# A change to a kernel

A Trainium2 kernel in raw Bass. Each change is traced through the code before it is run; then its result is given, and at the end why.

## The inputs

From the reference program:

~~~python
D_MODEL = 1024
BATCH = 1
SEQ = 512
DEPTH = 1
D_CONV = D_MODEL
CONV_A_WIDTH = 31
D_RNN = 1536
N_RNN_HEADS = 16
RNN_HEAD_DIM = D_RNN // N_RNN_HEADS
CONV_B_WIDTH = 4
LRU_C = 8.0
D_FF = 4 * D_MODEL
EPS = 1e-6
SPLITS = (D_CONV, D_CONV, D_RNN, D_RNN, D_MODEL, D_MODEL)
D_IN = sum(SPLITS)
DEPTH_2 = 2
N_A_LAYERS = DEPTH_2 // 2
N_B_LAYERS = DEPTH_2 - N_A_LAYERS
HGRN_EXPAND = 128
HGRN_HEADS = D_MODEL // HGRN_EXPAND
HGRN_DK = HGRN_EXPAND
HGRN_DV = D_MODEL // HGRN_HEADS
HGRN_CHUNK = 64
MLA_HEADS = 16
MLA_NOPE = 128
MLA_ROPE = 64
MLA_V = 128
MLA_Q_LORA = 256
MLA_KV_LORA = 256
ROPE_THETA = 10000.0
QBLOCK = 128
D_FF_2 = 4 * D_MODEL
_drawn_inputs = setup_inputs
def setup_inputs(seed=0):
    out = dict(first_inputs(seed))
    for name, value in second_inputs(seed + 1).items():
        if name != "x":
            out[name + "_2"] = value
    return out
def setup_inputs(seed=0):
    import zlib
    import numpy as np
    out = dict(_drawn_inputs(seed))
    spreads = {}
    factors = {'g_mix': 4.281,
     'conv_a_b': 2.858,
     'ln_g': 5.279,
     'ln_b': 6.024,
     'b_rg_a': 8.0,
     'b_rg_x': 8.0,
     'g_mlp': 2.754,
     'hgrn_norm_2': 3.411,
     'hgrn_g_norm_2': 4.615,
     'mla_norm_2': 8.0,
     'mla_q_norm_2': 8.0,
     'kv_in_norm_2': 8.0,
     'kv_norm_2': 8.0,
     'final_norm_2': 8.806,
     'mlp_norm_2': 3.877}
    for name, (base, spread) in spreads.items():
        noise = np.random.default_rng([zlib.crc32(name.encode()), seed]).standard_normal(out[name].shape)
        drawn = base * np.exp(spread * noise) if base else spread * noise
        out[name] = __import__('jax').numpy.asarray(drawn.astype(out[name].dtype))
    for name, factor in factors.items():
        out[name] = (out[name] * factor).astype(out[name].dtype)
    return out
~~~

## The kernel

This version passes the check below. Parts that the changes do not touch are left out, as marked.

~~~python
from contextlib import ExitStack
import numpy as np
import concourse.bass as bass
from concourse import mybir
P = 128
T = 512
TB = T // P
D = 1024
KD = D // P
D_RNN = 1536
RT = D_RNN // P
TAPS_A = 31
# ... lines 13 to 15 left out
NOPE, ROPE = 128, 64
# ... lines 17 to 19 left out
SCALE = float(NOPE + ROPE) ** -0.5
# ... lines 21 to 58 left out
FIRST = {}
_at = 0
for _name, _n in CHUNKS:
    FIRST[_name] = _at
# ... lines 63 to 68 left out
def build_program(nc, a, out):
    ctx = ExitStack()
    with ctx:
        top = [nc.sbuf_base + (-nc.sbuf_base) % 32]
        def place(name, shape, dt, at=None):
            size = int(np.prod(shape[1:])) * (1 if dt == U8 else 4)
            where = top[0] if at is None else at
            if at is None:
                top[0] += size + (-size) % 32
            return nc.alloc_sbuf_tensor_at(name, list(shape), dt, offset=where), where
        def sem(name):
            return ctx.enter_context(nc.semaphore(name))
        raw, _ = place("raw", [P, 2, 2048], F32)
        w_hi, _ = place("w_hi", [P, 2, 2048], F32R)
        w_lo, _ = place("w_lo", [P, 2, 2048], F32R)
        vec, _ = place("vec", [P, N_COLUMNS], F32)
        ident, _ = place("ident", [P, P], F32)
        ones, _ = place("ones", [P, P], F32)
        small, _ = place("small", [P, 128], F32)
        tmp, a_tmp = place("tmp", [P, 4, T], F32)
        rst, a_rst = place("rst", [P, 2, T], F32)
        X, _ = place("X", [P, KD, T], F32)
        XH, a_xh = place("XH", [P, KD, T], F32R)
        XL, _ = place("XL", [P, KD, T], F32R)
        S = top[0]
        TILE = T * 4
        x_tm, _ = place("x_tm", [P, TB, D], F32, S)
        CO, _ = place("CO", [P, KD, T], F32, S)
        MH, _ = place("MH", [P, KD, T], F32R, S)
        V, _ = place("V", [P, RT, T], F32, S + 8 * TILE)
        VGH, _ = place("VGH", [P, RT, T], F32R, S + 8 * TILE)
        G, _ = place("G", [P, RT, T], F32, S + 20 * TILE)
        VGL, _ = place("VGL", [P, RT, T], F32R, S + 20 * TILE)
        XBR_MORE = RT * 4 * 4
        XBR, _ = place("XBR", [P, RT, 4 + T], F32, S + 20 * TILE)
        SBG, _ = place("SBG", [P, KD, T], F32, S + 32 * TILE + XBR_MORE)
        ML, _ = place("ML", [P, KD, T], F32R, S + 32 * TILE + XBR_MORE)
        XHU, _ = place("XHU", [P, KD, T], F32R, S + 8 * TILE)
        XLU, _ = place("XLU", [P, KD, T], F32R, S + 32 * TILE + XBR_MORE)
        GA, _ = place("GA", [P, KD, T], F32, S + 40 * TILE + XBR_MORE)
        M, _ = place("M", [P, KD, T], F32, S + 40 * TILE + XBR_MORE)
        PAD = TAPS_A - 1
        UP, _ = place("UP", [P, 2, PAD + T], F32, a_tmp)
        VH, _ = place("VH", [P, 3, T], F32R, S + 32 * TILE + XBR_MORE)
        VL, _ = place("VL", [P, 3, T], F32R, S + 35 * TILE + XBR_MORE)
# ... lines 114 to 117 left out
        at_end = S + 48 * TILE + XBR_MORE
        FH, _ = place("FH", [P, KD, T], F32R, S)
        FL, _ = place("FL", [P, KD, T], F32R, S + KD * TILE)
        base = S
        OH, _ = place("OH", [P, KD, T], F32R, base)
        OL, _ = place("OL", [P, KD, T], F32R, base + 8 * TILE)
# ... lines 124 to 133 left out
        at_h, made = base + 16 * TILE, []
# ... lines 135 to 139 left out
        AH, _ = place("AH", [P, HEADS_M, T], F32R, a_xh)
        AL, _ = place("AL", [P, HEADS_M, T], F32R, S)
        base = S + 16 * TILE
        KN, _ = place("KN", [P, 4, T], F32, base)
        QN, _ = place("QN", [P, 4, T], F32, base + 4 * TILE)
        VT, _ = place("VT", [P, TB, 512], F32, base + 8 * TILE)
# ... lines 146 to 154 stand in the diff
        neg_t, _ = place("neg_t", [P, P], F32, base + 27 * TILE + 512)
        CKH, _ = place("CKH", [P, 2, T], F32R, base + 28 * TILE)
        CKL, _ = place("CKL", [P, 2, T], F32R, base + 30 * TILE)
        CQH, _ = place("CQH", [P, 2, T], F32R, a_tmp)
        CQL, _ = place("CQL", [P, 2, T], F32R, a_tmp + 2 * TILE)
        CQ, _ = place("CQ", [P, 8, T], F32, S + 8 * TILE)
        CK, _ = place("CK", [P, 8, T], F32, S)
        XH2, _ = place("XH2", [P, KD, T], F32R, base)
        XL2, _ = place("XL2", [P, KD, T], F32R, base + 8 * TILE)
        y_tm, _ = place("y_tm", [P, TB, D], F32, S)
        assert max(at_end, at_h, base + 32 * TILE) <= nc.sbuf_usable_end, (
            max(at_end, at_h, base + 32 * TILE) - nc.sbuf_usable_end)
        ps = ctx.enter_context(nc.psum_tensor("ps", [P, 8, T], F32))
# ... lines 168 to 170 left out
        halves = sem("halves")
        parts_in = sem("parts_in")
        consts_in = sem("consts_in")
        x_in = [sem(f"x_in_{n}") for n in range(4)]
        ident_in = sem("ident_in")
        out_done = sem("out_done")
        S_ = {}
        def s_(name):
            if name not in S_:
                S_[name] = sem(name)
            return S_[name]
        taken_over = {
# ... lines 183 to 190 stand in the diff
            return s_(taken_over[name][0]), value + taken_over[name][1]
        kinds = {
            "norm": ["n_mix"],
            "scaled": ["n_mlp0", "n_hg", "n_mlp1", "n_mla", "n_kv", "n_mlp2"],
            "small": ["cq", "ckv"],
            "mlp": ["mlp0", "mlp1", "mlp2"],
            "sum": ["wo", "hwo", "mwo"],
        }
        kind_of = {n: kind for kind, stages in kinds.items() for n in stages}
        def signals(n, what):
            if kind_of[n] == "norm":
                return {"sq": TB, "mean": 1, "ln": 1, "inv": 1}.get(what, KD)
            if kind_of[n] == "scaled":
                if what in ("hi", "lo"):
                    return KD
                return 0 if n in ("n_hg", "n_mla") else {"sq": KD, "add": KD - 1, "mean": 1, "ln": 1, "inv": 1}[what]
# ... lines 207 to 218 left out
        def dcol(name, k):
            return vec[:, bass.ds(k + COLUMN[name], 1)]
# ... lines 221 to 230 left out
        class Count:
            def __init__(self, eng, name):
                self.eng, self.sem, self.at = eng, s_(name), 0
            def put(self, instruction):
                instruction.then_inc(self.sem, 1)
                self.at = self.at + 1
                return self.at
            def wait(self, value=None):
                self.eng.wait_ge(self.sem, self.at if value is None else value)
        def inverse_act(act, n, width, dst=None):
            act.activation(rst[:, 0], ps[:, 7], ACT.Ln, bias=col("eps"), scale=1.0 / width).then_inc(sig(n, "ln"), 1)
# ... lines 242 to 244 left out
        def norm_dve(dve, n, gain, between):
            for k in range(KD + 1):
# ... lines 247 to 253 left out
                if k >= 1:
                    dve.wait_ge(*at(n, "hi", k))
                    dve.tensor_tensor(XL[:, k - 1], tmp[:, 2 + (k - 1) % 2], XH[:, k - 1].bitcast(F32),
                                      ALU.subtract).then_inc(sig(n, "lo"), 1)
        def scaled_act(act, n, k, ready, gain, off=0, xh=XH):
            act.wait_ge(*ready)
            act.activation(xh[:, k], X[:, k], ACT.Copy, scale=col(gain, off + k)).then_inc(sig(n, "hi"), 1)
        def square_act(act, n, k):
            if k >= 4:
                act.wait_ge(*at(n, "add", k - 4 + (k == 4)))
# ... lines 264 to 268 left out
        def scaled_dve(dve, n, k, gain, off=0, xh=XH, xl=XL):
            dve.wait_ge(*at(n, "hi", k + 1))
            dve.scalar_tensor_tensor(xl[:, k], X[:, k], col(gain, off + k), xh[:, k].bitcast(F32), ALU.mult,
                                     ALU.subtract).then_inc(sig(n, "lo"), 1)
        def square_dve(dve, n, k):
# ... lines 274 to 276 left out
            if k >= 2:
                dve.wait_ge(*at(n, "add", k - 1))
            dve.tensor_tensor(rst[:, 0], rst[:, 0] if k >= 2 else tmp[:, 0], tmp[:, k % 4], ALU.add)\
                .then_inc(sig(n, "add"), 1)
        def squares_pe(pe, n):
            pe.wait_ge(*at(n, "add", KD - 1))
            pe.matmul(ps[:, 7], ones[:], rst[:, 0], start=True, stop=True).then_inc(sig(n, "mean"), 1)
        block = ctx.enter_context(nc.Block())
        @block.sync
        def _(sp):
            sp.dma_start(ident[:], a["ident"]).then_inc(ident_in, 16)
            sp.dma_start(vec[:], a["vectors"]).then_inc(consts_in, 16)
            def load_x(h):
                cols = slice(h * 256, h * 256 + 256)
                sp.dma_start(x_tm[:, :, cols], a["x"][:, :, cols].rearrange("b (t p) d -> p (b t) d", p=P)).then_inc(x_in[h], 16)
            def slot_free(c):
                sp.wait_ge(lo_done, c + 1)
# ... lines 294 to 301 left out
            def load1(c, s, w, col0, kt):
                slot_free(c)
                v = raw[:, s, 0:kt * P].rearrange("p (k n) -> p k n", k=kt)
                for h in range(2):
                    sp.dma_start(v[:, h * kt // 2:(h + 1) * kt // 2],
                                 w[h * kt * P // 2:(h + 1) * kt * P // 2, bass.ds(col0, P)]
                                 .rearrange("(k p) n -> p k n", p=P)).then_inc(raw_in[s], 16)
# ... lines 309 to 315 left out
            sp.dma_start(ones[:], a["ones"]).then_inc(consts_in, 16)
# ... lines 317 to 326 left out
            with sp.Fori(0, 4) as i:
                for s in range(2):
                    load1(2 * i + c + s, s, a["w_b_out"], i * 256 + P * s, RT)
            sp.wait_ge(s_("lru_done"), 3 + RT)
            sp.dma_start(X[:], x_keep).then_inc(s_("x_back"), 16)
            c = FIRST["ya"]
            with sp.Fori(0, 2) as i:
                for s in range(2):
                    load8(2 * i + c + s, s, a["w_a_out"], i * 512 + 256 * s)
            c = FIRST["wo"]
            with sp.Fori(0, 2) as i:
                for s in range(2):
                    load8(2 * i + c + s, s, a["w_o"], i * 512 + 256 * s)
            def load_mlp(c, up, down):
                with sp.Fori(0, 4) as q:
                    with sp.Fori(0, 2) as i:
                        for s in range(2):
                            load8(8 * q + 2 * i + c + s, s, up, q * Q_FF + i * 512 + 256 * s)
                    with sp.Fori(0, 2) as i:
                        for s in range(2):
                            load8(8 * q + 2 * i + c + 4 + s, s, down, i * 512 + 256 * s, q * Q_FF)
            load_mlp(FIRST["mlp0"], a["w_1"], a["w_2"])
            c = FIRST["hg"]
            with sp.Fori(0, HEADS_H) as h:
                for s, ws in enumerate((("hgrn_w_q_2", "hgrn_w_f_2"), ("hgrn_w_g_2", "hgrn_w_i_2"))):
                    slot_free(2 * h + c + s)
                    sp.sem_inc(s_("slot_seen"), 1)
                    v = raw[:, s].rearrange("p (k n) -> p k n", k=8)
                    for n, w in enumerate(ws):
                        sp.dma_start(v[:, :, n * P:(n + 1) * P],
                                     a[w][:, bass.ds(h * P, P)].rearrange("(k p) n -> p k n", p=P)).then_inc(raw_in[s], 16)
            c = FIRST["hwo"]
            with sp.Fori(0, 2) as i:
                for s in range(2):
                    load8(2 * i + c + s, s, a["hgrn_w_o_2"], i * 512 + 256 * s)
            load_mlp(FIRST["mlp1"], a["mlp_w_up_2"][0], a["mlp_w_down_2"][0])
            c = FIRST["kvq"]
            load8(c, 0, a["mla_w_dq_2"], 0)
            load1(c + 1, 1, a["kv_w_dkv_2"], 0, 8)
            load1(c + 2, 0, a["kv_w_dkv_2"], P, 8)
            slot_free(c + 3)
            v = raw[:, 1, 0:8 * P].rearrange("p (k n) -> p k n", k=8)
            for h in range(2):
                sp.dma_start(v[:, :, h * ROPE:(h + 1) * ROPE],
# ... lines 371 to 396 stand in the diff
            for half in range(2):
                for b, (ready, n) in enumerate((("y_act", 1), ("y_dve", 1), ("y_act", 2), ("y_dve", 2))):
                    sp.wait_ge(s_(ready), 2 * half + n)
                    cols = slice(512 * half, 512 * half + 512)
                    sp.dma_start(out[0, b * P:(b + 1) * P, cols], y_tm[:, b, cols]).then_inc(out_done, 16)
            sp.wait_ge(out_done, 16 * 2 * TB)
        @block.gpsimd
        def _(pool):
            pool.sem_inc(lo_done, 2)
            def split_lo(c, s):
                pool.wait_ge(hi_done, c + 1)
                pool.tensor_tensor(w_lo[:, s], raw[:, s], w_hi[:, s].bitcast(F32), ALU.subtract)\
                    .then_inc(lo_done, 1)
            with pool.Fori(0, N_CHUNKS // 2) as i:
# ... lines 411 to 413 left out
        def _(act):
            def split_hi(c, s):
                act.wait_ge(raw_in[s], 16 * (c - s) + 32)
                act.wait_ge(halves, 2 * c + 2)
                act.activation(w_hi[:, s], raw[:, s], ACT.Copy).then_inc(hi_done, 1)
            split_hi(0, 0)
            act.wait_ge(consts_in, 32)
            act.sem_inc(s_("z_evac"), 4)
            for k in range(KD):
                act.wait_ge(s_("x_turned"), k + 1)
                act.activation(XHU[:, k], ps[:, X_BANKS[k]], ACT.Copy, scale=col("g_mix", k)).then_inc(s_("xu_hi"), 1)
# ... lines 425 to 433 left out
            act.activation(small[:, 100:104], small[:, 96:100], ACT.Ln, bias=col("eps"), scale=1.0 / D)\
                .then_inc(sig(n, "ln"), 1)
            act.wait_ge(*at(n, "ln", 1))
            act.activation(small[:, 104:108], small[:, 100:104], ACT.Exp, scale=-0.5).then_inc(sig(n, "inv"), 1)
            act.wait_ge(s_("lam_abs"), 2)
            act.activation(small[:, 24:36], small[:, 12:24], ACT.Exp, scale=-1.0).then_inc(s_("lam_e"), 1)
# ... lines 440 to 448 left out
            def scaled_hi(ks):
                for k in ks:
                    act.wait_ge(*at("n_mix", "t", k + 1))
                    act.activation(XH[:, k], tmp[:, 2 + k % 2], ACT.Copy).then_inc(sig("n_mix", "hi"), 1)
# ... lines 453 to 463 left out
            def z_act(c, kind, i):
                dst, off, func, bias = KINDS[kind]
                if (kind, i) == ("gb", 0):
                    act.wait_ge(s_("v_done"), RT)
                if kind == "sa":
                    act.wait_ge(s_("u_done"), 2 * i + 2)
# ... lines 470 to 498 left out
            def roots_act(i):
                for j in range(3):
                    act.activation(LR_S[j], LR_S[j], ACT.Sqrt, scale=-1.0).then_inc(s_("lru_s"), 1)
# ... lines 502 to 514 left out
            act.activation(rst[:, 1], ps[:, 7], ACT.Copy, scale=1.0 / D).then_inc(s_("mu_done"), 1)
# ... lines 516 to 524 left out
            act.activation(rst[:, 0], ps[:, 7], ACT.Ln, bias=col("eps"), scale=1.0 / D).then_inc(s_("ln_inv"), 1)
            act.wait_ge(s_("ln_inv"), 1)
            act.activation(rst[:, 1], rst[:, 0], ACT.Exp, scale=-0.5).then_inc(s_("ln_inv"), 1)
# ... lines 528 to 531 left out
            for k in range(KD):
                act.wait_ge(s_("ln_u"), k + 1)
                act.activation(XH[:, k], CO[:, k], ACT.Copy).then_inc(s_("uh_done"), 1)
# ... lines 535 to 537 left out
            for j in range(4):
                split_hi(c + j + 2, j % 2)
                for t in (2 * j, 2 * j + 1):
                    act.wait_ge(s_("m_done"), t + 1)
                    act.activation(MH[:, t], M[:, t], ACT.Copy).then_inc(s_("mh_done"), 1)
# ... lines 543 to 583 left out
            def after_mlp0(k):
                act.wait_ge(*at("mlp0", "dn", 28 + k + 1))
                act.activation(XH[:, k], X[:, k], ACT.Copy, scale=small[:, 48 + k:49 + k]).then_inc(sig("n_hg", "hi"), 1)
# ... lines 587 to 589 left out
                act.activation(tmp[:, 2 + k % 2], X[:, k], ACT.Square, scale=col("g_final", k)).then_inc(s_("f_sq"), 1)
# ... lines 591 to 594 left out
            for n in range(2):
# ... lines 596 to 601 left out
                act.activation(FR[:] if n == 0 else rst[:, 1], rst[:, n], ACT.Exp, scale=-0.5).then_inc(s_("f_r"), 1)
            c = FIRST["hg"]
            def gates_act(h, first=False):
# ... lines 605 to 607 left out
                act.activation(HF[:], HF[:], ACT.Identity, scale=small[:, bass.ds(h + 112, 1)],
                               bias=small[:, bass.ds(h + 88, 1)]).then_inc(s_("hf_f"), 1)
# ... lines 610 to 613 left out
                act.activation(HK[:], HF[:], ACT.Identity, scale=-1.0, bias=ones[:, 0:1]).then_inc(s_("hk_done"), 1)
# ... lines 615 to 635 left out
            def root_out(h):
                act.wait_ge(s_("h_mean"), h + 1)
                act.activation(rst[:, 0], ps[:, 7], ACT.Ln, bias=col("eps"), scale=1.0 / P).then_inc(s_("h_ms"), 1)
                act.wait_ge(s_("h_ms"), h + 2)
                act.activation(rst[:, 1], rst[:, 0], ACT.Exp, scale=-0.5).then_inc(s_("h_inv"), 1)
            def out_act(h):
                act.wait_ge(s_("h_t2"), h + 1)
                act.activation(OH[:, bass.ds(h, 1)], tmp[:, 1:2], ACT.Copy).then_inc(s_("oh_done"), 1)
            def head_act(h, n, more=True, first=False):
# ... lines 645 to 652 left out
                act.activation(HV[:, n].rearrange("p b v -> p (b v)"), ps[:, 5], ACT.Copy).then_inc(s_("h_v"), 1)
                act.wait_ge(s_("h_kt"), h + 1)
                act.activation(HKT[:].rearrange("p b d -> p (b d)"), ps[:, 7, 0:384], ACT.Copy).then_inc(s_("h_kt_c"), 1)
# ... lines 656 to 666 left out
            act.sem_inc(s_("h_ms"), 1)
# ... lines 668 to 678 left out
            act.dma_start(cos_t[:], a["cos"]).then_inc(consts_in, 16)
            act.dma_start(sin_t[:], a["sin"]).then_inc(consts_in, 16)
            act.dma_start(swap_t[:], a["swap"]).then_inc(consts_in, 16)
# ... lines 682 to 686 left out
            c = FIRST["kvq"]
# ... lines 688 to 697 left out
            def small_rest(n, W, hi):
                act.wait_ge(*at(n, "mean", 1))
                inverse_act(act, n, LORA, W[:, 6])
                if n == "ckv":
                    split_hi(c + 5, 1)
                for k in range(2):
                    act.wait_ge(*at(n, "t", k + 1))
                    act.activation(hi[:, k], W[:, 2 + k], ACT.Copy).then_inc(sig(n, "hi"), 1)
            small_squares("cq", CQ)
            split_hi(c + 3, 1)
            small_rest("cq", CQ, CQH)
            split_hi(c + 4, 0)
            act.sem_inc(att("a_exp", 0)[0], 4)
            act.sem_inc(att("a_ptc", 0)[0], 2)
            small_squares("ckv", CK)
            small_rest("ckv", CK, CKH)
            c = FIRST["att"]
            def queries_act(i, heads):
                for h in heads:
                    act.wait_ge(*att("qn_mm", 4 * i + h + 1))
                    act.activation(QN[:, h], ps[:, h], ACT.Copy, scale=SCALE).then_inc(att("qn_done", 0)[0], 1)
            def values_out(i, blocks):
                for b in blocks:
                    if b < TB - 1:
                        act.wait_ge(*att("vt_mm", 3 * i + b + 1))
                    else:
                        act.wait_ge(halves, half_at(2 * i + c + 1, 1))
                    act.activation(VT[:, b], ps[:, 4 + b], ACT.Copy).then_inc(att("vt_done", 0)[0], 1)
# ... lines 726 to 732 stand in the diff
                split_hi(2 * i + c + 2, 0)
                values_out(i, range(2))
                def exps(h, blocks):
                    for b in blocks:
                        act.wait_ge(*att("a_max", 16 * i + 4 * h + b + 1))
# ... lines 738 to 741 left out
                def turned(h, blocks):
                    for b in blocks:
                        act.wait_ge(*att("a_pt", 16 * i + 4 * h + b + 9))
                        act.wait_ge(*att("a_pv", 4 * i + h + 1))
                        act.activation(PT[:, rows(b)], ps[:, 4 + b % 2, 0:(b + 1) * P], ACT.Copy).then_inc(att("a_ptc", 0)[0], 1)
                def out_hi(h):
                    act.wait_ge(*att("a_pv", 4 * i + h + 2))
                    act.activation(AH[:, bass.ds(4 * i + h, 1)], ps[:, 6:7], ACT.Copy).then_inc(att("ah_done", 0)[0], 1)
# ... lines 750 to 769 left out
            with act.Fori(0, 3) as i:
                head_group(i)
            head_group(3, more=False)
            sum_act("mwo", 8, "n_mlp2", "mlp_norm_2", 8, XH2)
            def after_mlp2(k):
# ... lines 775 to 778 left out
                act.activation(X[:, k], X[:, k], ACT.Copy, scale=col("final_norm_2", k)).then_inc(s_("y_gain"), 1)
# ... lines 780 to 785 left out
            act.activation(small[:, 100:104], small[:, 96:100], ACT.Exp, scale=-0.5).then_inc(s_("y_inv"), 1)
# ... lines 787 to 792 left out
        def _(dve):
# ... lines 794 to 802 left out
            def low_half(k):
                dve.wait_ge(s_("xu_hi"), k + 1)
                dve.scalar_tensor_tensor(XLU[:, k], ps[:, X_BANKS[k]], col("g_mix", k), XHU[:, k].bitcast(F32), ALU.mult,
                                         ALU.subtract).then_inc(s_("xu_lo"), 1)
# ... lines 807 to 842 left out
            dve.scalar_tensor_tensor(ch, rr, -8.0, nl, ALU.mult, ALU.add).then_inc(s_("ch_done"), 1)
# ... lines 844 to 846 left out
            dve.tensor_copy(rst[:, 1], ps[:, 7]).then_inc(s_("r_row"), 1)
            dve.wait_ge(s_("r_row"), 1)
            SCALED = [CO[:, 0], CO[:, 1], GA[:, 0], GA[:, 1]] + [XBR[:, j, 4:4 + T] for j in range(4)]
            def columns_scaled(ns):
                for n in ns:
                    dve.wait_ge(halves, half_at(n // 2, n % 2))
                    dve.tensor_tensor(SCALED[n], ps[:, n % 4], rst[:, 1], ALU.mult).then_inc(s_("z_scaled"), 1)
# ... lines 854 to 861 left out
            def gated(i):
                for n in range(2):
                    t = 2 * i + n
                    dve.wait_ge(ev, evacuated("g", t))
                    dve.tensor_tensor(UP[:, n, PAD:PAD + T], CO[:, t], GA[:, t], ALU.mult).then_inc(s_("u_done"), 1)
            def conv_a(i, taps):
                base = i * (2 * TAPS_A + 2)
                for tap in taps:
                    for n in range(2):
# ... lines 871 to 873 left out
                        src = UP[:, n, tap:tap + T]
                        w = col("conv_a_w", t * TAPS_A + tap)
                        if tap == 0:
                            dve.wait_ge(s_("u_done"), t + 1)
                            dve.tensor_scalar(acc, src, w, col("conv_a_b", t), ALU.mult, ALU.add).then_inc(cs, 1)
                        elif tap == 1:
                            dve.tensor_scalar(acc, src, w, None, ALU.mult).then_inc(cs, 1)
                        else:
                            dve.wait_ge(cs, base + 2 * (tap - 2) + n + 1)
                            dve.scalar_tensor_tensor(dst, src, w, acc, ALU.mult, ALU.add).then_inc(cs, 1)
            def conv_a_out(i):
                base = i * (2 * TAPS_A + 2)
                for n in range(2):
                    t = 2 * i + n
                    dve.wait_ge(cs, base + 2 * (TAPS_A - 1) + n + 1)
                    dve.tensor_tensor(CO[:, t], ps[:, 4 + n], CO[:, t], ALU.add).then_inc(cs, 1)
                dve.wait_ge(cs, base + 2 * TAPS_A + 2)
            def conv_b(i):
                for k in range(TAPS_B):
                    for j in range(4):
                        t = 4 * i + j
                        src = XBR[:, t, 1 + k:1 + k + T]
# ... lines 896 to 899 left out
                        if k == 0:
# ... lines 901 to 903 left out
                            dve.tensor_scalar(acc, src, w, col("conv_b_b", t), ALU.mult, ALU.add).then_inc(part, 1)
# ... lines 905 to 1007 left out
                dve.tensor_tensor(XL[:, k], CO[:, k], XH[:, k].bitcast(F32), ALU.subtract).then_inc(s_("ul_done"), 1)
# ... lines 1009 to 1016 left out
                    dve.tensor_tensor(M[:, t], M[:, t], SBG[:, t], ALU.add).then_inc(s_("m_done"), 1)
                for t in (2 * j, 2 * j + 1):
                    dve.wait_ge(s_("mh_done"), t + 1)
                    dve.tensor_tensor(ML[:, t], M[:, t], MH[:, t].bitcast(F32), ALU.subtract).then_inc(s_("ml_done"), 1)
# ... lines 1021 to 1082 left out
            def after_mlp0(k):
                dve.wait_ge(*at("n_hg", "hi", k + 1))
                dve.scalar_tensor_tensor(XL[:, k], X[:, k], small[:, 48 + k:49 + k], XH[:, k].bitcast(F32), ALU.mult,
                                         ALU.subtract).then_inc(sig("n_hg", "lo"), 1)
# ... lines 1087 to 1106 left out
            dve.tensor_scalar(small[:, 112:120], small[:, 88:96], -1.0, 1.0, ALU.mult, ALU.add).then_inc(s_("h_ready"), 1)
# ... lines 1108 to 1112 left out
            dve.tensor_tensor(rst[:, 1], rst[:, 1], FR[:], ALU.mult).then_inc(s_("f_sums"), 1)
# ... lines 1114 to 1122 left out
            def levels_dve(h, levels):
                for l in levels:
# ... lines 1125 to 1127 left out
                    dve.sem_inc(s_("h_g_seen"), 1)
# ... lines 1129 to 1136 left out
            def states_dve(h, n):
                dve.wait_ge(s_("h_st"), h + 1)
                for b_ in range(3):
# ... lines 1140 to 1142 left out
                    else:
                        dve.wait_ge(s_("h_s"), 3 * h + b_)
                        dve.scalar_tensor_tensor(HS[:, b_], HS[:, b_ - 1], HEB[:, n, b_ * P + P - 1:b_ * P + P], st,
                                                 ALU.mult, ALU.add).then_inc(s_("h_s"), 1)
# ... lines 1147 to 1149 left out
            def scan_dve(h):
                dve.wait_ge(s_("h_ln"), h + 1)
                dve.tensor_tensor_scan(HF[:], reset[:], HF[:], 0.0, ALU.mult, ALU.add).then_inc(s_("h_scan"), 1)
# ... lines 1153 to 1158 left out
            def decays_dve(h, levels):
                for l in levels:
# ... lines 1161 to 1164 left out
                    dve.tensor_tensor(ev[:, :, 0], ref, bv[:, :, 0], ALU.subtract).then_inc(s_("h_arg"), 1)
                    dve.tensor_tensor(ev[:, :, 1], bv[:, :, 1], ref, ALU.subtract).then_inc(s_("h_arg"), 1)
# ... lines 1167 to 1184 left out
            def keep_dve(s):
                dve.wait_ge(lo_done, FIRST["hwo"] + s + 3)
# ... lines 1187 to 1189 left out
            def head_dve(h, n, more=True):
# ... lines 1191 to 1221 left out
                dve.tensor_tensor(OL[:, bass.ds(h, 1)], tmp[:, 1:2], OH[:, bass.ds(h, 1)].bitcast(F32), ALU.subtract)\
                    .then_inc(s_("ho_done"), 1)
                dve.scalar_tensor_tensor(X[:, bass.ds(h, 1)], X[:, bass.ds(h, 1)], dcol("g_final", h),
                                         FR[:].rearrange("p (a t) -> p a t", a=1), ALU.mult, ALU.mult)
            dve.sem_inc(s_("h_t1"), 1)
# ... lines 1227 to 1234 left out
            with dve.Fori(0, HEADS_H // 2 - 1) as i:
# ... lines 1236 to 1248 left out
            c = FIRST["kvq"]
            def small_copy(n, W, bank, ready):
                for k in range(2):
                    dve.wait_ge(halves, ready[k])
                    dve.tensor_tensor(W[:, k], ps[:, bank + k], rst[:, 1], ALU.mult).then_inc(sig(n, "c"), 1)
            def small_norm_dve(n, W, gain, hi, lo):
                dve.wait_ge(*at(n, "inv", 1))
                for k in range(2):
                    dve.scalar_tensor_tensor(W[:, 2 + k], W[:, k], col(gain, k), W[:, 6], ALU.mult, ALU.mult)\
                        .then_inc(sig(n, "t"), 1)
                for k in range(2):
                    dve.wait_ge(*at(n, "hi", k + 1))
                    dve.tensor_tensor(lo[:, k], W[:, 2 + k], hi[:, k].bitcast(F32), ALU.subtract).then_inc(sig(n, "lo"), 1)
            small_copy("cq", CQ, 0, [half_at(c), half_at(c)])
# ... lines 1263 to 1296 stand in the diff
                        dg = ps[:, b, b * P:(b + 1) * P]
                        dve.wait_ge(*att("a_qk", t + 1))
                        dve.tensor_tensor(dg, dg, neg_t[:], ALU.add).then_inc(att("a_mask", 0)[0], 1)
                        dve.wait_ge(*att("a_mask", t + 1))
                        dve.tensor_reduce(small[:, 100 + b:101 + b], ps[:, b, 0:(b + 1) * P], AX, ALU.max, negate=True)\
                            .then_inc(att("a_max", 0)[0], 1)
                def scale_rows(h, blocks):
                    for b in blocks:
# ... lines 1305 to 1310 left out
                def out_lo(h):
                    dve.wait_ge(*att("ah_done", 4 * i + h + 1))
                    dve.tensor_tensor(AL[:, bass.ds(4 * i + h, 1)], ps[:, 6:7], AH[:, bass.ds(4 * i + h, 1)].bitcast(F32),
                                      ALU.subtract).then_inc(att("al_done", 0)[0], 1)
# ... lines 1315 to 1327 left out
            sum_scaled("mwo", 1, att("al_done", 1 + HEADS_M), "n_mlp2", "mlp_norm_2", 8, XH2, XL2)
            def after_mlp2(k):
# ... lines 1330 to 1334 left out
                dve.tensor_tensor(rst[:, 0], rst[:, 0] if k >= 2 else tmp[:, 0], tmp[:, k % 4], ALU.add)\
# ... lines 1336 to 1343 left out
        def _(pe):
            pe.sem_inc(halves, 4)
# ... lines 1346 to 1379 left out
            def turn_x(k):
                pe.wait_ge(x_in[k // 2], 16)
# ... lines 1382 to 1435 left out
            def band_pe(c, i):
                chunk_in(c)
                pe.wait_ge(s_("vl_done"), 3 * i + 3)
# ... lines 1439 to 1556 left out
            c_o = FIRST["hwo"]
# ... lines 1558 to 1704 left out
            one_tile(c + 2, 0, 5, XH2, XL2, middle=lambda: small_norm_pe("cq", CQ))
            pe.wait_ge(*at("mlp1", "dn", 36))
            one_tile(c + 3, 1, 2, XH2, XL2, middle=lambda: small_norm_pe("ckv", CK))
            c = FIRST["att"]
            pe.wait_ge(*at("cq", "lo", 2))
            pe.sem_inc(att("a_pt", 0)[0], 8)
            pe.sem_inc(att("a_pv", 0)[0], 1)
# ... lines 1712 to 1720 left out
            def head_group(i, more=True):
# ... lines 1722 to 1726 left out
                for h in range(4):
                    if h == 0:
                        pe.wait_ge(*at("ckv", "lo", 2))
                    pe.wait_ge(*att("qn_done", 4 * i + h + 1))
                    mm = product(ps[:, h], part(w_hi, 1, h * P, 2, 512, P), part(w_lo, 1, h * P, 2, 512, P),
# ... lines 1732 to 1754 stand in the diff
                        pe.wait_ge(*att("a_pm", t + 1))
                        pe.wait_ge(*att("a_ptc", t + 1))
                        if h == 0 and b < 2:
                            pe.wait_ge(*att("vt_done", 4 * i + b + 1))
                        for j in range(b + 1):
# ... lines 1760 to 1762 left out
                def weigh(h):
                    pe.wait_ge(*att("al_done", 4 * i + h + 1))
                    pe.wait_ge(*att("vt_done", 4 * i + 4))
                    for b in range(TB):
                        pe.wait_ge(*att("a_ptc", 16 * i + 4 * h + b + 3))
                        for j in range(b + 1):
                            mm = pe.matmul(ps[:, 6, b * P:(b + 1) * P], VT[:, j, h * P:(h + 1) * P],
                                           PT[:, rows(b)][:, j * P:(j + 1) * P], start=j == 0, stop=j == b)
# ... lines 1771 to 1777 stand in the diff
                    if b < TB - 1:
                        mm.then_inc(att("vt_mm", 0)[0], 1)
                    else:
                        mm.then_inc(halves, 1)
                for h in range(3):
# ... lines 1783 to 1803 left out
            def first_of_out(ks):
                chunk_in(FIRST["mwo"])
# ... lines 1806 to 1808 left out
                        pe.wait_ge(*att("a_exp", 4 + 64 - 3))
                    pe.wait_ge(*att("al_done", 2 + k))
                    mm = product(ps[:, 0], [h[k]], [l[k]], [AH[:, k]], [AL[:, k]], start=k == 0, stop=k == HEADS_M - 1)
                    if k in (7, 15):
                        mm.then_inc(halves, 1)
# ... lines 1814 to 1820 stand in the diff
            head_group(3, more=False)
            first_of_out(range(11, HEADS_M))
            single(FIRST["mwo"], 16, lambda v: at("mwo", "x", v), AH, AL, begun=1)
            mlp_pe("mlp2", XH2, XL2)
            def turn_back(n):
# ... lines 1826 to 1836 left out
            for b in range(TB):
                t = slice(b * P, (b + 1) * P)
                pe.matmul(ps[:, 7, b:b + 1], rst[:, 0, t], ones[:, 0:1], start=True, stop=False)
# ... lines 1840 to 1849 left out
def rotary():
    half = ROPE // 2
    inv_freq = np.float32(10000.0) ** (-np.arange(half, dtype=np.float32) / np.float32(half))
# ... lines 1853 to 1855 left out
    swap[np.arange(P), np.arange(P) ^ half] = 1.0
# ... lines 1857 to 1909 left out
~~~

## The check

Each version is built for the chip and then run in the instruction-level simulator with its race detector on. The run must end, and the outputs must be finite and agree with the reference within bounds. A version can fail by a data race, a semaphore race, a deadlock, NaN or inf, wrong values, a read of memory that it has not written, or a refusal by the build. The simulator fills memory that was never written with NaN and refuses most reads of bytes that still belong to an earlier tile.

## Change 1, to the kernel above

~~~diff
--- before.py
+++ after.py
@@ -146,9 +146,12 @@
         TRIANGLE = TB * (TB + 1) // 2 * P
         PM, _ = place("PM", [P, 2, TRIANGLE], F32, base + 12 * TILE)
         PT, _ = place("PT", [P, TRIANGLE], F32, base + 17 * TILE)
-        QR, _ = place("QR", [P, 4, T], F32, base + 20 * TILE)
-        KR, _ = place("KR", [P, T], F32, base + 24 * TILE)
-        KR_ODD, _ = place("KR_ODD", [P, T], F32, a_rst + TILE)
+        QS, _ = place("QS", [P, 4, T], F32R, base + 20 * TILE)
+        KRH, _ = place("KRH", [P, T], F32R, base + 24 * TILE)
+        KRL, _ = place("KRL", [P, T], F32R, a_rst + TILE)
+        QRAW, _ = place("QRAW", [P, 2, T], F32, S + 12 * TILE)
+        QSW, _ = place("QSW", [P, 2, T], F32, S + 14 * TILE)
+        QLO, _ = place("QLO", [P, 2, T], F32R, S + 14 * TILE)
         cos_t, _ = place("cos_t", [P, T], F32, base + 25 * TILE)
         sin_t, _ = place("sin_t", [P, T], F32, base + 26 * TILE)
         swap_t, _ = place("swap_t", [P, P], F32, base + 27 * TILE)
@@ -183,8 +186,8 @@
             "a_exp": ("lru_b", RT), "a_mask": ("lru_e", RT), "a_max": ("lru_iv", RT),
             "a_pm": ("lru_m1", RT), "a_pt": ("lru_r", 0), "a_ptc": ("lru_s", RT), "a_pv": ("lru_t", RT),
             "a_qk": ("lru_x", 0), "a_rs": ("vg_hi", RT), "ah_done": ("vg_t", RT), "al_done": ("vh_done", RT),
-            "kn_done": ("vl_done", RT), "qn_done": ("gb_zz", 0), "qr_a": ("gb_p", 0),
-            "qr_done": ("gb_th", 0), "qr_raw": ("gb_g", 0), "qr_swap": ("u_done", KD),
+            "kn_done": ("vl_done", RT), "qn_done": ("m_done", KD), "qr_a": ("mh_done", KD),
+            "qr_done": ("ml_done", KD), "qr_raw": ("ul_done", KD), "qr_swap": ("u_done", KD),
             "vt_done": ("x_fm", KD), "qn_mm": ("xc_sq", KD), "vt_mm": ("xc_add", KD - 1),
         }
         def att(name, value):
@@ -371,26 +374,44 @@
                              a["kv_w_dkv_2"][:, LORA:LORA + ROPE].rearrange("(k p) n -> p k n", p=P))\
                     .then_inc(raw_in[1], 16)
             c = FIRST["att"]
-            with sp.Fori(0, 4) as i:
+            src = a["mla_w_uq_2"].rearrange("(k p) (h n) -> k p h n", p=P, n=NOPE + ROPE)
+            def load_queries(i):
                 slot_free(2 * i + c)
-                src = a["mla_w_uq_2"].rearrange("(k p) (h n) -> k p h n", p=P, n=NOPE + ROPE)
                 for k in range(2):
                     sp.dma_start(raw[:, 0, k * 512:(k + 1) * 512].rearrange("p (h n) -> p h n", h=4),
-                                 src[k][:, bass.ds(i * 4, 4), 0:NOPE]).then_inc(parts_in, 16)
+                                 src[k][:, 4 * i:4 * i + 4, 0:NOPE]).then_inc(parts_in, 16)
                     sp.dma_start(raw[:, 0, 1024 + k * 256:1280 + k * 256].rearrange("p (h n) -> p h n", h=4),
-                                 src[k][:, bass.ds(i * 4, 4), NOPE:NOPE + ROPE]).then_inc(parts_in, 16)
+                                 src[k][:, 4 * i:4 * i + 4, NOPE:NOPE + ROPE]).then_inc(parts_in, 16)
                 sp.wait_ge(parts_in, i * 64 + 64)
                 sp.sem_inc(raw_in[0], 32)
+            def load_latent(i):
                 slot_free(2 * i + c + 1)
-                sp.sem_inc(s_("slot_seen"), 1)
                 for h, w in enumerate(("kv_w_uk_2", "kv_w_uv_2")):
                     sp.dma_start(raw[:, 1, h * 1024:(h + 1) * 1024].rearrange("p (k n) -> p k n", k=2),
-                                 a[w][:, bass.ds(i * 512, 512)].rearrange("(k p) n -> p k n", p=P))\
+                                 a[w][:, 512 * i:512 * i + 512].rearrange("(k p) n -> p k n", p=P))\
                         .then_inc(raw_in[1], 16)
-            c = FIRST["mwo"]
-            with sp.Fori(0, 4) as i:
-                for s in range(2):
-                    load1(2 * i + c + s, s, a["mla_w_o_2"], i * 256 + P * s, 16)
+            def cross_queries(i):
+                half = ROPE // 2
+                for p in range(2):
+                    sp.wait_ge(*att("qr_raw", 2 * i + p + 1))
+                    for r in range(0, P, half):
+                        s = r ^ half
+                        sp.dma_start(QSW[r:r + half, p], QRAW[s:s + half, p]).then_inc(x_in[p], 16)
+                for p in range(2):
+                    sp.wait_ge(*att("qr_done", 2 * i + p + 1))
+                    sp.dma_start(QS[ROPE:P, 2 * p].bitcast(F32), QLO[0:ROPE, p].bitcast(F32)).then_inc(x_in[2 + p], 16)
+                    sp.dma_start(QS[0:ROPE, 2 * p + 1].bitcast(F32), QLO[ROPE:P, p].bitcast(F32)).then_inc(x_in[2 + p], 16)
+            load_queries(0)
+            load_latent(0)
+            for i in range(3):
+                load_queries(i + 1)
+                load_latent(i + 1)
+                cross_queries(i)
+            c_o = FIRST["mwo"]
+            for n in range(8):
+                load1(n + c_o, n % 2, a["mla_w_o_2"], P * n, 16)
+                if n == 1:
+                    cross_queries(3)
             load_mlp(FIRST["mlp2"], a["mlp_w_up_2"][1], a["mlp_w_down_2"][1])
             for s in range(2):
                 load8(N_CHUNKS + s, s, a["mlp_w_down_2"][1], 512 + 256 * s, 3 * Q_FF)
@@ -726,7 +747,7 @@
             def head_group(i, more=True):
                 for h in range(2):
                     act.wait_ge(halves, half_at(2 * i + c, 1))
-                    act.activation(QR[:, 2 + h], ps[:, 4 + h], ACT.Copy, scale=SCALE).then_inc(att("qr_raw", 0)[0], 1)
+                    act.activation(QRAW[:, h], ps[:, 4 + h], ACT.Copy, scale=SCALE).then_inc(att("qr_raw", 0)[0], 1)
                 for h in range(4):
                     act.wait_ge(halves, half_at(2 * i + c + 1, 0))
                     act.activation(KN[:, h], ps[:, h], ACT.Copy).then_inc(att("kn_done", 0)[0], 1)
@@ -1263,34 +1284,41 @@
             small_norm_dve("cq", CQ, "mla_q_norm_2", CQH, CQL)
             small_copy("ckv", CK, 4, [half_at(c + 1), half_at(c + 2)])
             dve.wait_ge(halves, half_at(c + 3))
-            dve.tensor_tensor(QR[:, 2], ps[:, 2], rst[:, 1], ALU.mult).then_inc(s_("kr_raw"), 1)
+            dve.tensor_tensor(CQ[:, 7], ps[:, 2], rst[:, 1], ALU.mult).then_inc(s_("kr_raw"), 1)
+            small_norm_dve("ckv", CK, "kv_norm_2", CKH, CKL)
             dve.wait_ge(consts_in, 32 + 32 + 64)
             dve.wait_ge(s_("kr_raw"), 1)
             kc = chain
-            kc.put(dve.tensor_tensor(KR[:], QR[:, 2], cos_t[:], ALU.mult))
-            small_norm_dve("ckv", CK, "kv_norm_2", CKH, CKL)
+            kc.put(dve.tensor_tensor(CK[:, 5], CQ[:, 7], cos_t[:], ALU.mult))
             dve.wait_ge(s_("kr_swap"), 1)
             kc.put(dve.tensor_tensor(CK[:, 7], ps[:, 6], sin_t[:], ALU.mult))
             kc.wait()
-            kc.put(dve.tensor_tensor(KR[:], KR[:], CK[:, 7], ALU.add))
+            kc.put(dve.tensor_tensor(CK[:, 5], CK[:, 5], CK[:, 7], ALU.add))
             kc.wait()
-            kc.put(dve.memset(KR_ODD[0:ROPE], 0.0))
-            kc.put(dve.tensor_copy(KR_ODD[ROPE:P], KR[ROPE:P]))
+            kc.put(dve.tensor_copy(KRH[:], CK[:, 5]))
             kc.wait()
-            kc.put(dve.memset(KR[ROPE:P], 0.0))
+            kc.put(dve.tensor_tensor(KRL[:], CK[:, 5], KRH[:].bitcast(F32), ALU.subtract))
             kc.wait()
             dve.wait_ge(*at("ckv", "lo", 2))
             dve.wait_ge(*at("cq", "lo", 2))
             dve.sem_inc(att("al_done", 0)[0], 1)
             with dve.Fori(0, 4) as i:
-                for h in range(2):
-                    dve.wait_ge(*att("qr_raw", 2 * i + h + 1))
-                    dve.wait_ge(*att("qr_swap", 2 * i + h + 1))
-                    dve.tensor_tensor(rst[:, 0], ps[:, 6 + h], sin_t[:], ALU.mult).then_inc(att("qr_a", 0)[0], 1)
-                    dve.tensor_tensor(QR[:, h], QR[:, 2 + h], cos_t[:], ALU.mult).then_inc(att("qr_a", 0)[0], 1)
-                    dve.wait_ge(*att("qr_a", 4 * i + 2 * h + 2))
-                    dve.tensor_tensor(QR[:, h], QR[:, h], rst[:, 0], ALU.add).then_inc(att("qr_done", 0)[0], 1)
-                    dve.wait_ge(*att("qr_done", 2 * i + h + 1))
+                qa = att("qr_a", 0)[0]
+                for p in range(2):
+                    n = 12 * i + 6 * p
+                    dve.wait_ge(*att("qr_raw", 2 * i + p + 1))
+                    dve.tensor_tensor(rst[:, 0], QRAW[:, p], cos_t[:], ALU.mult).then_inc(qa, 1)
+                    dve.wait_ge(x_in[p], 64 * i + 80)
+                    dve.tensor_tensor(QSW[:, p], QSW[:, p], sin_t[:], ALU.mult).then_inc(qa, 1)
+                    dve.wait_ge(*att("qr_a", n + 2))
+                    dve.tensor_tensor(QRAW[:, p], rst[:, 0], QSW[:, p], ALU.add).then_inc(qa, 1)
+                    dve.wait_ge(*att("qr_a", n + 3))
+                    dve.tensor_copy(QS[:, 2 * p], QRAW[:, p]).then_inc(qa, 1)
+                    dve.wait_ge(*att("qr_a", n + 4))
+                    dve.tensor_copy(QS[ROPE:P, 2 * p + 1], QS[ROPE:P, 2 * p].bitcast(F32)).then_inc(qa, 1)
+                    dve.tensor_tensor(QLO[:, p], QRAW[:, p], QS[:, 2 * p].bitcast(F32), ALU.subtract).then_inc(qa, 1)
+                    dve.wait_ge(*att("qr_a", n + 6))
+                    dve.sem_inc(att("qr_done", 0)[0], 1)
                 def row_max(h, blocks):
                     for b in blocks:
                         t = 16 * i + 4 * h + b
@@ -1732,23 +1760,32 @@
                                  tiles(CKH, 2), tiles(CKL, 2))
                     if h == 0:
                         pe.wait_ge(*att("al_done", 4 * i + 1))
-                        for pair_ in range(2):
-                            pe.wait_ge(*att("qr_raw", 2 * i + pair_ + 1))
-                            pe.matmul(ps[:, 6 + pair_], swap_t[:], QR[:, 2 + pair_], start=True, stop=True)\
-                                .then_inc(att("qr_swap", 0)[0], 1)
                 mm.then_inc(halves, 1)
                 def values(b):
                     return product_x(ps[:, 4 + b], part(w_hi, 1, 1024, 2, 512, 512), part(w_lo, 1, 1024, 2, 512, 512),
                                      [CKH[:, k, b * P:(b + 1) * P] for k in range(2)],
                                      [CKL[:, k, b * P:(b + 1) * P] for k in range(2)])
                 def scores(h, blocks=range(TB)):
-                    kr = (KR, KR_ODD)[h % 2]
-                    for b in blocks:
+                    def nope(b):
                         n = (b + 1) * P
                         pe.wait_ge(*att("a_exp", 16 * i + 4 * h + b + 1))
                         pe.matmul(ps[:, b, 0:n], QN[:, h, b * P:n], KN[:, h, 0:n], start=True, stop=False)
-                        pe.matmul(ps[:, b, 0:n], QR[:, h // 2, b * P:n], kr[:, 0:n], start=False, stop=True)\
+                    def rope(b):
+                        n = (b + 1) * P
+                        if h % 2 == 0 and b == 0:
+                            pe.wait_ge(x_in[2 + h // 2], 32 * i + 48)
+                        pe.matmul(ps[:, b, 0:n], QS[:, h, b * P:n], KRH[:, 0:n], start=False, stop=False)
+                        pe.matmul(ps[:, b, 0:n], QS[:, h, b * P:n], KRL[:, 0:n], start=False, stop=True)\
                             .then_inc(att("a_qk", 0)[0], 1)
+                    if h == 0:
+                        for b in blocks:
+                            nope(b)
+                        for b in blocks:
+                            rope(b)
+                    else:
+                        for b in blocks:
+                            nope(b)
+                            rope(b)
                 def turn(h, blocks):
                     for b in blocks:
                         t = 16 * i + 4 * h + b
@@ -1771,7 +1808,6 @@
                     mm.then_inc(att("a_pv", 0)[0], 1)
                 for b in range(TB):
                     if b == 2:
-                        pe.wait_ge(*att("qr_done", 2 * i + 2))
                         pe.wait_ge(*att("kn_done", 4 * i + 4))
                         scores(0)
                     mm = values(b)
@@ -1814,7 +1850,7 @@
             queries_pe(0, range(2))
             pe.wait_ge(consts_in, 32 + 32 + 64)
             pe.wait_ge(s_("kr_raw"), 1)
-            pe.matmul(ps[:, 6], swap_t[:], QR[:, 2], start=True, stop=True).then_inc(s_("kr_swap"), 1)
+            pe.matmul(ps[:, 6], swap_t[:], CQ[:, 7], start=True, stop=True).then_inc(s_("kr_swap"), 1)
             queries_pe(0, range(2, 4))
             with pe.Fori(0, 3) as i:
                 head_group(i)
~~~

### Trace

1. Hunks, in diff order.
- Layout: QR, KR and KR_ODD go. New F32R tiles are QS at base+20..24 TILE, KRH at base+24, KRL at a_rst+TILE, and QLO. QRAW takes S+12..14; QSW and QLO both take S+14..16.
- `taken_over`: qn_done, qr_a, qr_done and qr_raw move to m_done, mh_done, ml_done and ul_done, offset KD.
- sync: the Fori becomes Python loops. `cross_queries` adds DMAs QRAW→QSW on x_in[0..1] and QLO→QS on x_in[2..3].
- scalar: the raw rope queries go to QRAW.
- vector: the key rope is built in CQ[:,7], CK[:,5], KRH and KRL; `small_norm_dve("ckv")` moves ahead of the cosine multiply; the query loop is rewritten.
- tensor: the swap matmuls for queries and the qr_done wait go; scores use QS with KRH and KRL; the key swap reads CQ[:,7].

2. Arithmetic of the packed scores. DVE copies QRAW[:,p] to QS[:,2p], then QS[ROPE:P,2p] to QS[ROPE:P,2p+1]. The DMAs put QLO[0:64] in QS[64:128,2p] and QLO[64:128] in QS[0:64,2p+1]. Head 2p therefore has hi in rows 0..63 and lo in 64..127; head 2p+1 has them reversed. The key columns are loaded twice, as `v[:, :, h * ROPE:(h + 1) * ROPE]` for both h, so KRH and KRL repeat on both halves. The product is (hi+lo)·(krh+krl). The swap `s = r ^ half` gives 0↔32 and 64↔96, matching `np.arange(P) ^ half`. The values close.

3. Do the x_in counts fit? Each x_in[n] holds 16 from `load_x`. For p=0, four DMAs add 64 per group: 80, 144, 208, 272, matching `64 * i + 80` for i=0..3. For x_in[2+p], two DMAs add 32: 48, 80, 112, 144, matching `32 * i + 48`. Every wait asks for the full sum. As the Trainium skill's DMA page says, only the full count shows landed data, and that is what is used.

4. qr_a counts: six increments per p, two p per group, so n = 12i+6p. For i=0, p=0 the waits are 2, 3, 4 and 6. For i=3, p=1, n=42 and the last wait is 48. qr_done rises once per p, matching SP's `2 * i + p + 1`. The printed bases agree: ul_done, m_done, mh_done and ml_done are incremented over KD tiles.

5. Can SP deadlock? Before `cross_queries(i)`, `load_latent(i+1)` needs lo_done ≥ 2i+c+4. With the initial 2, that means chunks through 2i+c+1 are split, and these are the chunks group i itself uses. For i=0 that is chunk c+1, split by ACT in `split_hi(c + 5, 1)` with c = kvq, before the group starts. `load_queries(1)` needs only chunk c, split in `split_hi(c + 4, 0)`. For group 3, n=1 of the mwo loads needs chunk c+7, the group's own latent. No printed cycle.

6. QS reuse. DVE overwrites QS in group i+1 after its own `row_max` waited a_qk for all heads of group i, and a_qk sits on the last matmul that reads QS. SP writes QS only after qr_done. QLO overwrites QSW[:,p] after qr_a n+4, past the sine multiply and the add that read it. Closed.

7. AL covers S..S+16 TILE, so AL[12..13] is QRAW and AL[14..15] is QSW/QLO. They are written only in group 3 by `out_lo`. The QLO[:,0] DMA is covered by x_in[2], waited at h=0. QLO[:,1] is covered by x_in[3] at h=2. AL[15] is written after head 3's a_pv and ah_done. Closed.

8. KRL replaces rst[:,1]. Its last prior reader there is the multiply into CQ[:,7], whose kr_raw DVE waits. The loop uses rst[:,0] only. Closed.

9. CQ spans S+8..S+16, so CQ[:,7] is S+15 TILE, which is also QSW[:,1]. CQ[:,7] has two readers: PE's swap matmul and DVE's `tensor_tensor(CK[:, 5], CQ[:, 7], cos_t[:], ALU.mult)`. The first overwrite is group 0's DMA `QSW[r:r + half, 1]`. Is the DVE read finished before that DMA?

10. SP's gates before the DMA are slot_free for chunks c+2 and c+3, parts_in, and qr_raw ≥ 2. The slots need splits by ACT and Pool of chunks c and c+1; ACT issues both before it waits for ckv's "t". qr_raw comes from ACT after `halves, half_at(2 * i + c, 1)`, the rope query half produced by PE. PE before that waits kr_raw, the constants and cq's "lo", all earlier than the cosine multiply. The bodies of `queries_pe` and the start of PE's `head_group` are left out, so a wait there cannot be ruled out.

11. What does ACT's last DVE wait cover? `small_rest("ckv")` waits "t" 1 and 2. DVE's order is now t0, t1, wait hi, lo0, lo1, wait kr_raw, cosine multiply. ACT's hi precedes DVE's lo0, so ACT can run on into qr_raw while DVE is still at lo0 or lo1. In the old order the cosine multiply preceded `small_norm_dve("ckv")`, so ACT's waits on "t" came after its issue. The move removes that.

12. Do later signals help? The multiply feeds `chain`, then `al_done` 1, which PE waits in the KN loop of `head_group` before `halves` of chunk c+1. qr_raw needs only chunk c's second half, and no printed wait of SP before that DMA needs al_done. The swap matmul's wait is on kr_raw, and kr_swap is awaited by DVE after the multiply, so it runs the wrong way. No printed edge joins the DVE read of CQ[:,7] to the DMA write of QSW[:,1].

13. QRAW itself overlays CQ[:,4..5] and QSW[:,0] overlays CQ[:,6]. CQ[:,6] is last read by cq's t multiplies, which ACT awaited. These close. Only tile 7 is exposed.

14. Accumulation: for h=0 four nope matmuls open banks 0..3 and the rope ones finish them. Each bank carries one group, so the zero-region rule is kept.

15. Weighing: counts, values and slots hold. The one finding is the unordered read of CQ[:,7] by DVE against the SP DMA into QSW[:,1] in group 0. In time the read very probably comes first, so values would survive, but a race detector asks for order. The forecast is a data race, tempered by the PE lines left out.

Verdict before the run: it fails with a data race (chance of passing: 39 in 100).

### Result

The version failed with a data race.

~~~text
PsumBankConflict: PSUM bank conflict (core 0): PE WRITE(ps) and the earlier Activation READ(ps) both use PSUM bank 4, partitions 0-31, and nothing orders them: the earlier instruction is Activation instruction #659 and engine PE is only synchronized with Activation instructions through #658.
Prior Instruction I-2523 : ACT Activation wait:S[halves]>=R[Activation_tmp_2520] out=[dt.float32@QRAW_110_set:[[1024, 128], [1, 512]]] in=[dt.float32@ps_set+2048:[[4096, 128], [1, 512]], 0, 0.07216878364870322, 0] func=ActivationFunctionType.Copy  update:S[ul_done]++1
Current Instruction I-11689 :  PE Matmult out=[dt.float32@ps_set+2048:[[4096, 128], [1, 512]]] in=[dt.float32r@w_hi_50_set+3072:[[4096, 128], [1, 512]], dt.float32r@CKH_117_set:[[1024, 128], [1, 128]]] start_tensor_calc=True stop_tensor_calc=False tile_size=(128, 128) tile_position=(0, 0) 
~~~

## Trying a fix

The message names PE's matmul from `w_hi` and `CKH` into bank 4, `values(0)`, against Activation #659, the copy of `ps[:, 4]` into `QRAW[:, 0]` that raises ul_done, now qr_raw; PE is synchronized only through #658. The diff removed PE's waits on qr_raw together with the swap matmuls. `values(0)` and `values(1)` rewrite banks 4 and 5, so PE must wait for qr_raw 2i+2 first. The old place at h == 0 suits both banks; banks 6 and 7 lost only swap products that no longer exist. A second lost edge is the one in steps 9 to 12: DVE's read of `CQ[:, 7]` against the first DMA into `QSW[:, 1]`. DVE raises al_done to 1 after that read and after kr_swap, so SP can wait for it.

~~~diff
--- before.py
+++ after.py
@@ -393,4 +393,5 @@
             def cross_queries(i):
                 half = ROPE // 2
+                sp.wait_ge(*att("al_done", 1))
                 for p in range(2):
                     sp.wait_ge(*att("qr_raw", 2 * i + p + 1))
@@ -1761,4 +1762,5 @@
                     if h == 0:
                         pe.wait_ge(*att("al_done", 4 * i + 1))
+                        pe.wait_ge(*att("qr_raw", 2 * i + 2))
                 mm.then_inc(halves, 1)
                 def values(b):
~~~

With two qr_raw increments per group, 2i+2 covers both copies before either bank is rewritten, and ACT's copies need only the earlier query half, so PE cannot block itself. SP's wait for al_done 1 depends on chunks already loaded and on the key swap, which likely precedes group 0 entirely. Later al_done increments come from DVE after the counted one. The remaining risk lies in left-out lines and in faults that the bank conflict hid. Chance of passing: 77 in 100.

The patched version passed the check.

The run reported no bank conflict; the patched version was not run on a chip. The qr_raw wait cures the fault, but holds the key products of heads 1 to 3 too; by the printed lines, just before `values(0)` would suffice, which no run tried. The al_done wait is needed at most in group 0. Calling its edge "lost" guesses at left-out PE lines, and no run tested that hunk alone.

## Why change 1 failed

The deciding rule is the Trainium skill's on its PSUM page: two engines that touch one bank and quadrant must be ordered. That page says the chip neither stalls nor arbitrates: an actual overlap raises PSUM_COLLISION and corrupts the read. Whether the two would overlap on a chip was not run.

Before the change, `pe.wait_ge(*att("qr_raw", 2 * i + pair_ + 1))` in the pair loop protected both banks. The waits on kn_done and qr_done stood at b == 2, too late for `values(0)` and `values(1)`.

The trace in hindsight. The outcome was reached by a wrong cause. Step 9 raised, and steps 10 to 12 built, a race on CQ[:,7] between DVE and SP's DMA, which the run did not report.

Step 1 lists the swap matmuls and the qr_done wait as gone and omits the removed qr_raw waits. Step 15's "The one finding" is false: the unordered access to bank 4 was there too, and no step tested it.

The CQ[:,7] race rested partly on left-out PE lines. It remains open: the first failure may have hidden it, and the patched version never ran without the al_done wait that orders that read before the DMA. The recounted semaphore totals in steps 3 to 5 hold.

To carry over. When a change removes a consumer together with its semaphore wait, list every later access on that engine to the SBUF bytes, or the PSUM banks and quadrants, that the signalling engine used before its signal, and check that each pair that needs an order still has one.
